# A change to a kernel

A Trainium2 kernel in Tile for eight cores. Each change is traced through the code before it is run; then its result is given, and at the end why.

## The inputs

From the reference program:

~~~python
D_MODEL = 2048
BATCH = 1
SEQ = 256
DEPTH = 1
PLE_DIM = 256
EPS = 1e-6
SSM_EXPAND = 2
D_INNER = SSM_EXPAND * D_MODEL
SSM_HEAD_DIM = 64
SSM_HEADS = D_INNER // SSM_HEAD_DIM
SSM_GROUPS = 8
HEADS_PER_GROUP = SSM_HEADS // SSM_GROUPS
D_STATE = 128
CONV_WIDTH = 4
CHUNK = 128
CONV_DIM = D_INNER + 2 * SSM_GROUPS * D_STATE
D_POOL = D_MODEL
POOL_WINDOWS = (2, 4, 8, 16)
POOL_GROUPS = len(POOL_WINDOWS)
POOL_GROUP_DIM = D_POOL // POOL_GROUPS
D_FF = ((8 * D_MODEL // 3 + 255) // 256) * 256
IN_PROJ_DIM = D_INNER + CONV_DIM + SSM_HEADS + D_POOL + 2 * D_MODEL
kernel_name = "hybrid_ssd_pool_gated_block"
_drawn_inputs = setup_float32
def setup_float32(seed: int = 0) -> dict:
    key = jax.random.key(0)
    ks = jax.random.split(key, 24)
    f32 = jnp.float32
    def nrm(k, shape, scale):
        return jax.random.normal(k, shape, f32) * scale
    def gain(k, shape):
        return 1.0 + 0.1 * jax.random.normal(k, shape, f32)
    dt0 = jnp.exp(jax.random.uniform(ks[5], (DEPTH, SSM_HEADS), f32, math.log(1e-3), math.log(1e-1)))
    dt_bias = dt0 + jnp.log(-jnp.expm1(-dt0))
    a_log = jnp.log(jax.random.uniform(ks[6], (DEPTH, SSM_HEADS), f32, 1.0, 16.0))
    return {
        "x": nrm(ks[0], (BATCH, SEQ, D_MODEL), 1.0),
        "p": nrm(ks[1], (DEPTH, BATCH, SEQ, PLE_DIM), 1.0),
        "w_in": nrm(ks[2], (DEPTH, D_MODEL, IN_PROJ_DIM), D_MODEL ** -0.5),
        "conv_w": nrm(ks[3], (DEPTH, CONV_WIDTH, CONV_DIM), CONV_WIDTH ** -0.5),
        "conv_b": nrm(ks[4], (DEPTH, CONV_DIM), 0.02),
        "dt_bias": dt_bias,
        "a_log": a_log,
        "d_skip": gain(ks[7], (DEPTH, SSM_HEADS)),
        "ssm_norm_g": gain(ks[8], (DEPTH, D_INNER)),
        "w_ssm_out": nrm(ks[9], (DEPTH, D_INNER, D_MODEL), D_INNER ** -0.5),
        "w_pool_grp": nrm(ks[10], (DEPTH, POOL_GROUPS, POOL_GROUP_DIM, POOL_GROUP_DIM), POOL_GROUP_DIM ** -0.5),
        "pool_scale": gain(ks[11], (DEPTH, D_POOL)),
        "w_pool_out": nrm(ks[12], (DEPTH, D_POOL, D_MODEL), D_POOL ** -0.5),
        "w_mix_out": nrm(ks[13], (DEPTH, D_MODEL, D_MODEL), D_MODEL ** -0.5),
        "g_pre_mix": gain(ks[14], (DEPTH, D_MODEL)),
        "g_post_mix": gain(ks[15], (DEPTH, D_MODEL)),
        "g_pre_ffn": gain(ks[16], (DEPTH, D_MODEL)),
        "g_post_ffn": gain(ks[17], (DEPTH, D_MODEL)),
        "w_ffn_in": nrm(ks[18], (DEPTH, D_MODEL, 2 * D_FF), D_MODEL ** -0.5),
        "w_ffn_out": nrm(ks[19], (DEPTH, D_FF, D_MODEL), D_FF ** -0.5),
        "w_ple_proj": nrm(ks[20], (DEPTH, PLE_DIM, D_MODEL), PLE_DIM ** -0.5),
        "w_ple_gate": nrm(ks[21], (DEPTH, D_MODEL, D_MODEL), D_MODEL ** -0.5),
    }
def setup_float32(seed=0):
    import zlib
    import numpy as np
    out = dict(_drawn_inputs(seed))
    spreads = {}
    factors = {'conv_b': 3.431}
    for name, (base, spread) in spreads.items():
        noise = np.random.default_rng([zlib.crc32(name.encode()), seed]).standard_normal(out[name].shape)
        drawn = base * np.exp(spread * noise) if base else spread * noise
        out[name] = __import__('jax').numpy.asarray(drawn.astype(out[name].dtype))
    for name, factor in factors.items():
        out[name] = (out[name] * factor).astype(out[name].dtype)
    return out
def setup_inputs():
    return {k: jnp.asarray(v).astype(jnp.bfloat16) for k, v in setup_float32(0).items()}
~~~

## The kernel

This version passes the check below. Parts that the changes do not touch are left out, as marked.

~~~python
import ml_dtypes
import numpy as np
import concourse.bass as bass
from concourse import mybir
BF = mybir.dt.bfloat16
F32 = mybir.dt.float32
ALU = mybir.AluOpType
ACT = mybir.ActivationFunctionType
ENG = mybir.EngineType
GROUPS = [list(range(8))]
EPS = 1e-6
NEG = -1.0e30
# ... lines 13 to 15 left out
        "w_ssm_out": (None, None, m),
        "w_pool_out": (None, None, m),
        "w_mix_out": (None, m, None),
        "w_ffn_out": (None, m, None),
        "w_ple_gate": (None, None, m),
        "w_ple_proj": (None, None, m),
    }
def pool_matrices():
    t = np.arange(256)[None, :]
    s = np.arange(256)[:, None]
    ms = []
    for w in (2, 4, 8, 16):
        m = ((s <= t) & (s > t - w)) / np.minimum(t + 1, w).astype(np.float64)
        m = m - (s == t)
        ms.append(m)
    return np.stack(ms).astype(np.float32).astype(ml_dtypes.bfloat16)
def kernel(tc, ins, outs):
    nc = tc.nc
    out = outs[0]
    ds = bass.ds
    x = ins["x"][0]
    with (
        tc.sbuf_pool(name="cst", bufs=1) as cst,
        tc.sbuf_pool(name="wts", bufs=1) as wts,
        tc.sbuf_pool(name="act", bufs=1) as act,
        tc.sbuf_pool(name="tmp", bufs=2) as tmp,
        tc.psum_pool(name="psa", bufs=1) as psa,
        tc.manual_schedule(engines={ENG.PE, ENG.Activation, ENG.DVE, ENG.SP}),
    ):
        rA = act.tile([128, 4096], BF, name="rA")
# ... lines 46 to 66 stand in the diff
        pat = {"ag": dict(repeat="R p f -> S p R f"), "a2a": dict(rearrange="R p S f -> S p R f")}[kind]
        inc = cc.remote_dma_broadcast_einops(dst_t, src_ap, remote_sem=s, **pat)
        cc.wait_inc(s, inc, acquire=[dst_t])
    def mmtile(shape, dt=F32, name="mm"):
        return psa.tile(shape, dt, name=name, tag="mm", bufs=4)
    def sptile(shape, dt=F32, name="sp"):
        return psa.tile(shape, dt, name=name, tag="sp", bufs=2)
    def cptile(shape, dt=F32, name="cp"):
        return psa.tile(shape, dt, name=name, tag="cp", bufs=2)
    def k1(shape, dt, name):
        return tmp.tile(shape, dt, name=name, tag="k1", bufs=7)
    def k2(shape, dt, name):
        return tmp.tile(shape, dt, name=name, tag="k2", bufs=7)
    def k4(shape, dt, name):
        return tmp.tile(shape, dt, name=name, tag="k4", bufs=3)
    def region(t, i, n):
        return t[:, i * 8 * n:(i + 1) * 8 * n].rearrange("p (r f) -> p r f", r=8)
    pall = region(W, 0, 1024)
# ... lines 85 to 94 stand in the diff
    onef = cst.tile([128, 128], F32, name="onef")
    msk = cst.tile([128, 128], BF, name="msk")
    sel = cst.tile([72, 8, 128], BF, name="sel")
    epst = cst.tile([128, 1], F32, name="epst")
# ... lines 99 to 110 stand in the diff
    G.affine_select(msk[:], msk[:], pattern=[[1, 128]], compare_op=ALU.is_ge, fill=NEG,
                    base=0, channel_multiplier=-1)
    G.memset(sel[:], 0.0)
    for q in range(3):
        s_ = sel[32 * q:32 * q + 8]
        G.memset(s_, 1.0)
        G.affine_select(s_, s_, pattern=[[-1, 8], [0, 128]], compare_op=ALU.is_equal, fill=0.0,
# ... lines 118 to 127 stand in the diff
        step = min(width, 256)
        for i in range(0, width, step):
            sync.dma_start(out=t[:, :, i:i + step], in_=w_in[:, :, ds(pid * width + (base + i), step)])
# ... lines 131 to 153 stand in the diff
    w_b, w_c = w_bc[:, 0], w_bc[:, 1]
    w_u = load_in("w_u", 10304, 256)
    mtab = nc.inline_tensor(pool_matrices(), name="pool_windows")
    m_sb = cst.tile([128, 2, 256], BF, name="m_sb")
    sync.dma_start(
        out=m_sb[:],
        in_=mtab[:].rearrange("g (a p) t -> g p a t", p=128)[ds(pid // 2, 1)].rearrange("g p a t -> (g p) a t"),
    )
    w_grp = wts.tile([128, 2, 512], BF, name="w_grp")
    sync.dma_start(
        out=w_grp[:],
        in_=ins["w_pool_grp"][0].rearrange("g (h c p) d -> (g h) p c d", h=2, p=128)[ds(pid, 1)]
        .rearrange("g p c d -> (g p) c d"),
    )
# ... lines 168 to 173 stand in the diff
        tc.add_manual_dep(ld.ins, name, SYNC, reason="pace")
    def paced(dst, src):
        ld = sync.dma_start(out=dst, in_=src)
        if len(chain) >= 3:
            pace_after(ld, chain[-3])
# ... lines 179 to 186 stand in the diff
    sync.dma_start(out=pt[:], in_=ins["p"][0, 0].rearrange("(a p) k -> p a k", p=128))
    w_po = wts.tile([128, 16, 256], BF, name="w_po", tag="w_bc")
    pov = ins["w_pool_out"][0].rearrange("(c p) n -> p c n", p=128)
    for i in range(2):
        paced(w_po[:, 8 * i:8 * i + 8], pov[:, 8 * i:8 * i + 8])
    w_so = wts.tile([128, 32, 256], BF, name="w_so", tag="w_x")
    sov = ins["w_ssm_out"][0].rearrange("(c p) n -> p c n", p=128)
    for i in range(4):
        paced(w_so[:, 8 * i:8 * i + 8], sov[:, 8 * i:8 * i + 8])
    w_mx = wts.tile([128, 2, 2048], BF, name="w_mx", tag="w_u")
    mxv = ins["w_mix_out"][0].rearrange("(c p) n -> p c n", p=128)
    for i in range(2):
        paced(w_mx[:, i], mxv[:, i])
    w_f = W[:].rearrange("p (c n) -> p c n", c=16)
    fv = ins["w_ffn_in"][0].rearrange("(c p) n -> p c n", p=128)
    def load_f(cuts):
        for lo, hi in zip(cuts, cuts[1:]):
            ks = slice(lo, hi)
            paced(w_f[:, ks, 0:704], fv[:, ks, ds(pid * 704, 704)])
# ... lines 206 to 212 stand in the diff
    w_pg = wts.tile([128, 16, 256], BF, name="w_pg", tag="w_gp")
    def load_fo(after):
        for i in range(4):
            ld = paced(w_o1[:, i], fo[128 * i:128 * i + 128, :])
            if i == 0:
                pace_after(ld, after)
        paced(w_o2[:, 0], fo[512:640, :])
        paced(w_o2[0:64, 1], fo[640:704, :])
        V.memset(w_o2[64:128, 1], 0.0)
    def load_pg(after):
        pgv = ins["w_ple_gate"][0].rearrange("(c p) n -> p c n", p=128)
        for i in range(2):
            ld = paced(w_pg[:, 8 * i:8 * i + 8], pgv[:, 8 * i:8 * i + 8])
            if i == 0:
                pace_after(ld, after)
    def rsq(dst, src, scale, lname):
        l = tmp.tile(list(dst.shape), F32, name=lname)
        A.activation(l[:], src, ACT.Ln, scale=scale, bias=epst[:])
        A.activation(dst, l[:], ACT.Exp, scale=-0.5)
    def sigmoid(e, src):
        A.activation(e, src, ACT.Exp, scale=-1.0)
        A.activation(e, e, ACT.Ln, bias=1.0)
        A.activation(e, e, ACT.Exp, scale=-1.0)
# ... lines 236 to 242 stand in the diff
    g_pre = act.tile([128, 16], F32, name="g_pre")
    V.tensor_copy(g_pre[:], gps_[:])
    ss = act.tile([128, 4], F32, name="ss")
    sst = act.tile([128, 2], F32, name="sst")
    rx = act.tile([128, 2], F32, name="rx")
    junk = k4([128, 2, 1024], BF, "junk")
    xn = k4([128, 2048], BF, "xn0"), k4([128, 2048], BF, "xn1")
    for a in range(2):
        A.activation(junk[:, 0], xt[:, a, 0:1024], ACT.Square, accum_out=ss[:, 2 * a:2 * a + 1])
        V.scalar_tensor_tensor(junk[:, 1], xt[:, a, 1024:2048], 1.0, xt[:, a, 1024:2048], op0=ALU.mult,
                               op1=ALU.mult, accum_out=ss[:, 2 * a + 1:2 * a + 2])
        V.tensor_tensor(sst[:, a:a + 1], ss[:, 2 * a:2 * a + 1], ss[:, 2 * a + 1:2 * a + 2], ALU.add)
# ... lines 255 to 261 stand in the diff
        for g4 in range(4):
            for c in range(4):
                k = 4 * g4 + c
                T.transpose(tps[g4][:, c, tk], xn[a][:, k * 128:(k + 1) * 128], idb[:])
        for g4 in range(4):
            if (a, g4) in ((0, 1), (0, 3), (1, 1)):
                for c in range(4):
                    k = 4 * g4 + c
                    A.activation(gx[:, k, tk], tps[g4][:, c, tk], ACT.Copy, scale=g_pre[:, k:k + 1])
# ... lines 271 to 276 stand in the diff
    px = [mmtile([128, 2, 256], name="pj")]
    proj(px[0][:, 0], w_x, 0)
    dps = cptile([128, 2, 8], name="dps")
    for a in range(2):
        for k in range(16):
            T.matmul(dps[:, a], lhsT=gx[:, k, a * 128:(a + 1) * 128], rhs=w_dt[:, k], start=k == 0, stop=k == 15)
    ab = act.tile([128, 8], F32, name="ab")
    A.activation(ab[:], hp[:, 1, :], ACT.Exp)
    dv = act.tile([128, 2, 8], F32, name="dv")
    V.tensor_tensor(dv[:], dps[:], hp[:, 0, :].unsqueeze(1).to_broadcast([128, 2, 8]), ALU.add)
    da = act.tile([128, 2, 8], F32, name="da")
    A.activation(da[:], dv[:], ACT.Abs)
    A.activation(da[:], da[:], ACT.Exp, scale=-1.0)
    A.activation(da[:], da[:], ACT.Ln, bias=1.0)
    dt = act.tile([128, 2, 8], F32, name="dt")
    V.scalar_tensor_tensor(dt[:], dv[:], 0.0, da[:], op0=ALU.max, op1=ALU.add)
    dta = act.tile([128, 2, 8], F32, name="dta")
    V.scalar_tensor_tensor(dta[:], dt[:], -1.0, ab[:].unsqueeze(1).to_broadcast([128, 2, 8]), op0=ALU.mult,
                           op1=ALU.mult)
    cv = act.tile([128, 6, 256], BF, name="cv")
    accs = {}
    def conv_taps(ch, ps):
        wk = ([pc[:, 4 * k + ch:4 * k + ch + 1] for k in range(4)] if ch < 4 else
              [pc[:, 16 + 4 * (ch - 4) + k:17 + 4 * (ch - 4) + k] for k in range(4)])
        acc = k1([128, 256], F32, "acc")
        accs[ch] = acc
        A.activation(acc[:], ps, ACT.Identity, scale=wk[3], bias=pc[:, 24 + ch:25 + ch])
        for s in (1, 2, 3):
            V.scalar_tensor_tensor(acc[:, s:256], ps[:, 0:256 - s], wk[3 - s], acc[:, s:256],
                                   op0=ALU.mult, op1=ALU.add)
    def conv_silu(ch):
# ... lines 308 to 324 stand in the diff
    cum = k1([8, 256], F32, "cum")
    V.tensor_tensor_scan(cum[:], one8[:], cps[:], 0.0, ALU.mult, ALU.add)
    c1 = k1([8, 256], F32, "c1")
    c2 = k1([8, 256], F32, "c2")
    hi1 = k1([8, 256], BF, "hi1")
    V.tensor_copy(spl[0:8], cum[:])
    V.tensor_tensor(c1[:], cum[:], spl[0:8], ALU.subtract)
    V.tensor_copy(hi1[:], c1[:])
# ... lines 333 to 338 stand in the diff
        ps = cptile([128, 2, 256], name="cum0")
        for q in range(2):
            h = 2 * hh + q
            T.matmul(ps[:, q], lhsT=sel[:, h], rhs=spl[:], start=True, stop=False, skip_group_check=True)
            T.matmul(ps[:, q, 0:128], lhsT=idb[:], rhs=msk[:], start=False, stop=True, skip_group_check=True)
        for q in range(2):
            h = 2 * hh + q
            A.activation(dec0[:, h], ps[:, q], ACT.Exp, bias=ncum[:, 0, h:h + 1])
    def decay1(hh):
        ps = cptile([128, 4, 128], name="cum1")
        for q in range(4):
            h = 4 * hh + q
            T.matmul(ps[:, q], lhsT=sel[:, h], rhs=spl[:, 128:256], start=True, stop=False)
            T.matmul(ps[:, q], lhsT=idb[:], rhs=msk[:], start=False, stop=True)
        for q in range(4):
            h = 4 * hh + q
# ... lines 355 to 394 stand in the diff
        sigmoid(e[:], ps[:])
# ... lines 396 to 401 stand in the diff
                 skip_group_check=True)
        T.matmul(plp[:, c, 128:256], lhsT=ut[:, 1, c * 128:(c + 1) * 128], rhs=m_sb[:, 1, 128:256],
# ... lines 404 to 425 stand in the diff
    xtp = sptile([128, 2, 512], BF, name="xtp")
    for a in range(2):
        for c in range(4):
            T.transpose(xtp[:, a, c * 128:(c + 1) * 128], cv[:, c, a * 128:(a + 1) * 128], idb[:])
    xdt = k2([128, 2, 8, 64], BF, "xdt")
# ... lines 431 to 438 stand in the diff
    for a in range(2):
        tk = slice(128 * a, 128 * a + 128)
        ps = sptile([128, 4, 128], name="yps")
        yps.append(ps)
        for c in range(4):
            T.matmul(ps[:, c], lhsT=dg[:, c], rhs=cv[:, c, tk], start=c == 0, stop=False, skip_group_check=True)
        for c in range(4):
            for hh in range(2):
                h = 2 * c + hh
                pr = slice(64 * hh, 64 * hh + 64)
                T.matmul(ps[pr, c], lhsT=xdt[:, 0, h], rhs=dec0[:, h, tk], start=False, stop=a == 0,
                         skip_group_check=True)
                if a == 1:
                    T.matmul(ps[pr, c], lhsT=xdt[:, 1, h], rhs=dec1[:, h], start=False, stop=True,
                             skip_group_check=True)
# ... lines 454 to 460 stand in the diff
        ysq.append(q)
    def ynorm(a):
        ps = cptile([128, 128], name="yss")
        for c in range(4):
            T.matmul(ps[:], lhsT=oneb[:], rhs=ysq[a][:, c], start=c == 0, stop=c == 3)
        ry = k1([128, 128], F32, "ry")
# ... lines 467 to 474 stand in the diff
        e = k2([128, 2, 256], F32, nm)
        for q in range(2):
            proj(ps[:, q], w, 128 * q)
            yield
        sigmoid(e[:], ps[:])
        eg.append(e)
        yield
    g1 = gate(w_gp, "egp")
    next(g1)
    ynorm(0)
# ... lines 485 to 492 stand in the diff
        for g in range(4):
            V.tensor_tensor(pv[:, g, 0, :, tk], pv[:, g, 0, :, tk], pv[:, g, 1, :, tk], ALU.add)
    pairsum(0)
# ... lines 496 to 525 stand in the diff
            V.tensor_copy(o, i)
    m1s = []
    def pool_out(h):
        tk = slice(128 * h, 128 * h + 128)
        ps = mmtile([128, 2, 128], name="pop")
        for q in range(2):
            for k in range(16):
                T.matmul(ps[:, q], lhsT=w_po[:, k, q * 128:(q + 1) * 128], rhs=pv[:, k // 4, 0, k % 4, tk],
                         start=k == 0, stop=k == 15)
        m1 = k1([128, 2, 128], F32, "m1")
        mul(m1[:], egp[:, :, tk], ps[:])
        m1s.append(m1)
    def ssm_mix(h, fill=()):
        fill = iter(fill)
# ... lines 540 to 606 stand in the diff
    pool_out(0)
    pairsum(1)
    ssm_mix(0)
    pool_out(1)
# ... lines 611 to 617 stand in the diff
    def ffn_in(h, fill=()):
        fill = iter(fill)
        hv = ha[h].rearrange("p r (c t) -> p c r t", t=16)
        hid = hids[h]
        for m in range(6):
            gps = mmtile([128, 2, 128], name="gup")
            for q in range(2 if m < 5 else 1):
                c0 = 128 * m if q == 0 else 768 + 128 * m
                for k in KO:
                    T.matmul(gps[:, q], lhsT=w_f[:, k, c0:c0 + 128], rhs=hv[:, k], start=k == KO[0],
                             stop=k == KO[-1])
            if m > 0:
                next(fill, None)
            n = 128 if m < 5 else 64
            e = tmp.tile([128, 128], F32, name="fe")
            sigmoid(e[0:n], gps[0:n, 0])
# ... lines 634 to 705 stand in the diff
~~~

## The check

Each version is built for the chip and then run in the instruction-level simulator with its race detector on. The run must end, and the outputs must be finite and agree with the reference within bounds. A version can fail by a data race, a semaphore race, a deadlock, NaN or inf, wrong values, a read of memory that it has not written, or a refusal by the build. The simulator fills memory that was never written with NaN and refuses most reads of bytes that still belong to an earlier tile. Tile gives a tile its slot at its first write; tiles of one tag take their slots in the order in which the code first writes them, while other ready work may be reordered; a deadlock over slots is found when the kernel is built.

## Change 1, to the kernel above

~~~diff
--- before.py
+++ after.py
@@ -46,21 +46,19 @@
         rB = act.tile([128, 4096], BF, name="rB")
         rC = act.tile([128, 8192], BF, name="rC")
         W = act.tile([128, 16 * 1408], BF, name="W")
-        xt = rA[:].rearrange("p (a n) -> p a n", a=2)
+        xt = W[:, 12288:16384].rearrange("p (a n) -> p a n", a=2)
         gpr = act.tile([16, 128], BF, name="gpr")
         nc.scalar.dma_start(out=gpr[:], in_=ins["g_pre_mix"][0].rearrange("(c p) -> c p", p=128))
         for a in range(2):
             for i in range(2):
                 nc.sync.dma_start(out=xt[:, a, 1024 * i:1024 * i + 1024],
                                   in_=x[a * 128:(a + 1) * 128, 1024 * i:1024 * i + 1024])
-        pid = nc.sync.partition_id()
-        pid_v = nc.vector.partition_id()
-        pid_a = nc.scalar.partition_id()
         shared = [rA[:], rB[:], rC[:], W[:, 0:8192]]
-        with tc.collective(replica_groups=GROUPS, shared_outs=shared, sems=13) as cc:
-            body(tc, nc, ins, out, ds, pid, pid_v, pid_a, cst, wts, act, tmp, psa, rA, rB, rC, W, xt, gpr, cc)
-def body(tc, nc, ins, out, ds, pid, pid_v, pid_a, cst, wts, act, tmp, psa, rA, rB, rC, W, xt, gpr, cc):
-    V, A, T = nc.vector, nc.scalar, nc.tensor
+        with tc.collective(replica_groups=GROUPS, shared_outs=shared, sems=16) as cc:
+            body(tc, nc, ins, out, ds, cst, wts, act, tmp, psa, rA, rB, rC, W, xt, gpr, cc)
+def body(tc, nc, ins, out, ds, cst, wts, act, tmp, psa, rA, rB, rC, W, xt, gpr, cc):
+    V, A, T, G = nc.vector, nc.scalar, nc.tensor, nc.gpsimd
+    A.preload_act_table_set("natural_log_exp_and_others")
     sem = iter(cc.sems)
     def xchg(dst_t, src_ap, kind):
         s = next(sem)
@@ -85,10 +83,6 @@
     yall = [region(rC, h, 512) for h in range(2)]
     rm = [region(rA, h, 256) for h in range(2)]
     ha = [region(rB, h, 256) for h in range(2)]
-    rf = [region(rC, h, 256) for h in range(2)]
-    xa = [region(rC, 2 + h, 256) for h in range(2)]
-    og = [region(rA, h, 256) for h in range(2)]
-    G = nc.gpsimd
     idf = cst.tile([128, 128], F32, name="idf")
     idb = cst.tile([128, 128], BF, name="idb")
     oneb = cst.tile([128, 128], BF, name="oneb")
@@ -99,12 +93,26 @@
     V.memset(oneb[:], 1.0)
     V.memset(epst[:], EPS)
     V.memset(onef[:], 1.0)
+    G.affine_select(idb[:], oneb[:], pattern=[[-1, 128]], compare_op=ALU.is_equal, fill=0.0,
+                    base=0, channel_multiplier=1)
+    pidg = G.partition_id()
+    prm = act.tile([30, 128], BF, name="prm")
+    prn = act.tile([56, 128], BF, name="prn")
+    hp = act.tile([128, 3, 8], BF, name="hp")
+    cw = ins["conv_w"][0]
+    cb_ = ins["conv_b"][0]
+    for i, nm in enumerate(("dt_bias", "a_log")):
+        G.dma_start(out=hp[:, i, :], in_=ins[nm][0][ds(pidg * 8, 8)].partition_broadcast(128))
+    G.dma_start(out=prm[0:16, :].rearrange("(k c) p -> k c p", k=4),
+                in_=cw[:, ds(pidg * 512, 512)].rearrange("k (c p) -> k c p", p=128))
+    for i in range(2):
+        G.dma_start(out=prm[16 + 4 * i:20 + 4 * i, :], in_=cw[:, ds(pidg * 128 + 4096 + 1024 * i, 128)])
+    G.dma_start(out=prm[24:28, :], in_=cb_[ds(pidg * 512, 512)].rearrange("(c p) -> c p", p=128))
+    G.dma_start(out=prm[28:30, :], in_=cb_[4096:6144].rearrange("(b n) -> b n", b=2)[:, ds(pidg * 128, 128)])
     spl = act.tile([72, 256], BF, name="spl")
     V.memset(spl[:], 0.0)
     one8 = act.tile([8, 256], F32, name="one8")
     V.memset(one8[:], 1.0)
-    G.affine_select(idb[:], oneb[:], pattern=[[-1, 128]], compare_op=ALU.is_equal, fill=0.0,
-                    base=0, channel_multiplier=1)
     G.affine_select(idf[:], onef[:], pattern=[[-1, 128]], compare_op=ALU.is_equal, fill=0.0,
                     base=0, channel_multiplier=1)
     G.memset(msk[:], 0.0)
@@ -118,10 +126,7 @@
                         base=0, channel_multiplier=1)
     sync = nc.sync
     x = ins["x"][0]
-    hp = act.tile([128, 3, 8], BF, name="hp")
-    for i, nm in enumerate(("dt_bias", "a_log")):
-        A.dma_start(out=hp[:, i, :], in_=ins[nm][0][ds(pid_a * 8, 8)].partition_broadcast(128))
-    A.preload_act_table_set("natural_log_exp_and_others")
+    pid = sync.partition_id()
     w_in = ins["w_in"][0].rearrange("(c p) n -> p c n", p=128)
     def load_in(name, base, width, tag=None):
         t = wts.tile([128, 16, width], BF, name=name, tag=tag or name)
@@ -131,23 +136,6 @@
         return t
     w_dt = load_in("w_dt", 10240, 8)
     w_x = load_in("w_x", 4096, 512)
-    prm = act.tile([86, 128], BF, name="prm")
-    cw = ins["conv_w"][0]
-    cb_ = ins["conv_b"][0]
-    def prow(r0, n, src):
-        sync.dma_start(out=prm[r0:r0 + n, :], in_=src)
-    for k in range(4):
-        prow(4 * k, 4, cw[k, ds(pid * 512, 512)].rearrange("(c p) -> c p", p=128))
-    prow(24, 4, cb_[ds(pid * 512, 512)].rearrange("(c p) -> c p", p=128))
-    for i in range(2):
-        prow(16 + 4 * i, 4, cw[:, ds(pid * 128 + 4096 + 1024 * i, 128)])
-    prow(28, 2, cb_[4096:6144].rearrange("(b n) -> b n", b=2)[:, ds(pid * 128, 128)])
-    prow(30, 4, ins["ssm_norm_g"][0][ds(pid * 512, 512)].rearrange("(c p) -> c p", p=128))
-    prow(34, 4, ins["pool_scale"][0].rearrange("(g n) -> g n", g=4)[ds(pid // 2, 1), :]
-         .rearrange("g (c p) -> (g c) p", p=128))
-    for i, nm in enumerate(("g_post_mix", "g_pre_ffn", "g_post_ffn")):
-        prow(38 + 16 * i, 16, ins[nm][0].rearrange("(c p) -> c p", p=128))
-    sync.dma_start(out=hp[:, 2, :], in_=ins["d_skip"][0][ds(pid * 8, 8)].partition_broadcast(128))
     w_bc = wts.tile([128, 2, 16, 128], BF, name="w_bc")
     for i in range(2):
         sync.dma_start(out=w_bc[:, i], in_=w_in[:, :, ds(pid * 128 + 8192 + 1024 * i, 128)])
@@ -168,6 +156,14 @@
     w_z = load_in("w_z", 0, 512)
     w_gp = load_in("w_gp", 14400, 256)
     w_gs = load_in("w_gs", 12352, 256)
+    def prow(r0, n, src):
+        sync.dma_start(out=prn[r0:r0 + n, :], in_=src)
+    prow(0, 4, ins["ssm_norm_g"][0][ds(pid * 512, 512)].rearrange("(c p) -> c p", p=128))
+    prow(4, 4, ins["pool_scale"][0].rearrange("(g n) -> g n", g=4)[ds(pid // 2, 1), :]
+         .rearrange("g (c p) -> (g c) p", p=128))
+    for i, nm in enumerate(("g_post_mix", "g_pre_ffn", "g_post_ffn")):
+        prow(8 + 16 * i, 16, ins[nm][0].rearrange("(c p) -> c p", p=128))
+    sync.dma_start(out=hp[:, 2, :], in_=ins["d_skip"][0][ds(pid * 8, 8)].partition_broadcast(128))
     chain = []
     SYNC = mybir.DependencyInfo(mybir.DependencyClass.Sync, mybir.DependencyReason.DATA)
     def pace_after(ld, name):
@@ -179,8 +175,8 @@
         chain.append(ld.ins.name)
         return ld
     xm = k4([32, 2048], BF, "xm")
-    for h in range(2):
-        sync.dma_start(out=xm[16 * h:16 * h + 16, :], in_=x[ds(pid * 16 + 128 * h, 16), :])
+    for r0, n, base in ((0, 16, 0), (16, 8, 128), (24, 8, 192)):
+        sync.dma_start(out=xm[r0:r0 + n, :], in_=x[ds(pid * n + base, n), :])
     w_pp = wts.tile([128, 2, 256], BF, name="w_pp")
     sync.dma_start(out=w_pp[:], in_=ins["w_ple_proj"][0].rearrange("(c p) n -> p c n", p=128))
     pt = act.tile([128, 2, 256], BF, name="pt")
@@ -206,7 +202,6 @@
             paced(w_f[:, ks, 768:1408], fv[:, ks, ds(pid * 704 + 5632, 640)])
         ks = slice(cuts[0], cuts[-1])
         paced(w_f[:, ks, 704:768], fv[:, ks, ds(pid * 704 + 5632 + 640, 64)])
-    load_f((6, 8, 11, 14, 16))
     fo = ins["w_ffn_out"][0]
     w_o1 = wts.tile([128, 4, 2048], BF, name="w_o1", tag="w_z")
     w_o2 = wts.tile([128, 2, 2048], BF, name="w_o2", tag="w_gs")
@@ -236,7 +231,7 @@
     def mul(dst, a, b):
         V.tensor_tensor(dst, a, b, ALU.mult)
     wm = sptile([128, 128], name="wm")
-    for i in range(75):
+    for i in range(60):
         T.matmul(wm[:], lhsT=oneb[:], rhs=oneb[:], start=True, stop=True)
     gps_ = cptile([128, 16], BF, name="gpps")
     T.transpose(gps_[:], gpr[:], idb[0:16, 0:16])
@@ -255,7 +250,7 @@
         rsq(rx[:, a:a + 1], sst[:, a:a + 1], 1.0 / 2048, f"l{a}")
     for a in range(2):
         V.tensor_scalar(xn[a][:], xt[:, a], rx[:, a:a + 1], None, op0=ALU.mult)
-    gx = rB[:].rearrange("p (c t) -> p c t", c=16)
+    gx = W[:, 8192:12288].rearrange("p (c t) -> p c t", c=16)
     tps = [mmtile([128, 4, 256], BF, name="tp") for _ in range(4)]
     for a in range(2):
         tk = slice(128 * a, 128 * a + 128)
@@ -271,6 +266,7 @@
             else:
                 V.tensor_tensor(gx[:, 4 * g4:4 * g4 + 4, tk], tps[g4][:, :, tk],
                                 g_pre[:, 4 * g4:4 * g4 + 4].unsqueeze(2).to_broadcast([128, 4, 128]), ALU.mult)
+    load_f((9, 11, 13, 16))
     def proj(ps, w, c0):
         for k in range(16):
             T.matmul(ps, lhsT=w[:, k, c0:c0 + 128], rhs=gx[:, k], start=k == 0, stop=k == 15)
@@ -308,17 +304,11 @@
         e = k1([128, 256], F32, "ce")
         sigmoid(e[:], accs[ch][:])
         mul(cv[:, ch], e[:], accs[ch][:])
-    pps = cptile([128, 86], BF, name="pps")
-    T.transpose(pps[:], prm[:], idb[0:86, 0:86])
-    pc = act.tile([128, 86], F32, name="pc")
+    proj(px[0][:, 1], w_x, 128)
+    pps = cptile([128, 30], BF, name="pps")
+    T.transpose(pps[:], prm[:], idb[0:30, 0:30])
+    pc = act.tile([128, 30], F32, name="pc")
     V.tensor_copy(pc[:], pps[:])
-    G_POST, G_FPRE, G_FPOST = (pc[:, 38 + 16 * i:54 + 16 * i] for i in range(3))
-    dcol = act.tile([128, 4], F32, name="dcol")
-    V.tensor_copy(dcol[0:64, :], hp[0:64, 2, 0::2])
-    V.tensor_copy(dcol[64:128, :], hp[64:128, 2, 1::2])
-    dg = act.tile([128, 4, 128], BF, name="dg")
-    proj(px[0][:, 1], w_x, 128)
-    conv_taps(0, px[0][:, 0])
     cps = cptile([8, 256], name="cps")
     for a in range(2):
         T.transpose(cps[:, a * 128:(a + 1) * 128], dta[:, a], idf[:])
@@ -333,6 +323,7 @@
     V.tensor_copy(spl[32:40], c1[:])
     V.tensor_tensor(c2[:], c1[:], hi1[:], ALU.subtract)
     V.tensor_copy(spl[64:72], c2[:])
+    conv_taps(0, px[0][:, 0])
     dec0 = k4([128, 8, 256], BF, "dec0")
     dec1 = k2([128, 8, 128], BF, "dec1")
     def decay0(hh):
@@ -355,40 +346,39 @@
             A.activation(dec1[:, h], ps[:, q], ACT.Exp, bias=ncum[:, 1, h:h + 1])
     px.append(mmtile([128, 2, 256], name="pj"))
     proj(px[1][:, 0], w_x, 256)
-    conv_taps(1, px[0][:, 1])
     nps = cptile([128, 2, 8], name="nps")
     for a in range(2):
         T.transpose(nps[:, a], cum[:, a * 128:(a + 1) * 128], idf[0:8, 0:8])
     ncum = act.tile([128, 2, 8], F32, name="ncum")
     V.tensor_scalar(ncum[:], nps[:], -1.0, None, op0=ALU.mult)
+    conv_taps(1, px[0][:, 1])
+    proj(px[1][:, 1], w_x, 384)
     decay0(0)
-    proj(px[1][:, 1], w_x, 384)
     conv_silu(0)
+    conv_taps(2, px[1][:, 0])
     conv_silu(1)
-    conv_taps(2, px[1][:, 0])
-    decay0(1)
     px.append(mmtile([128, 2, 256], name="pj"))
     proj(px[2][:, 0], w_b, 0)
     conv_taps(3, px[1][:, 1])
-    decay0(2)
+    decay0(1)
     conv_silu(2)
     proj(px[2][:, 1], w_c, 0)
     conv_taps(4, px[2][:, 0])
-    decay0(3)
+    decay0(2)
     conv_silu(3)
     conv_taps(5, px[2][:, 1])
     ups = mmtile([128, 2, 256], name="ups")
+    ut = k1([128, 2, 256], BF, "ut")
     for a in range(2):
         for k in range(16):
             T.matmul(ups[:, a], lhsT=gx[:, k, a * 128:(a + 1) * 128], rhs=w_u[:, k], start=k == 0, stop=k == 15)
         if a == 0:
-            decay1(0)
+            decay0(3)
             conv_silu(4)
         else:
-            decay1(1)
+            A.copy(ut[:], ups[:])
+            decay1(0)
             conv_silu(5)
-    ut = k1([128, 2, 256], BF, "ut")
-    A.copy(ut[:], ups[:])
     sz = k2([128, 4, 256], BF, "sz")
     def zsilu(i, ps):
         e = k2([128, 2, 256], F32, "ze")
@@ -396,6 +386,18 @@
         mul(sz[:, 2 * i:2 * i + 2], e[:], ps[:])
     pz = [mmtile([128, 2, 256], name="pj")]
     proj(pz[0][:, 0], w_z, 0)
+    ppn = cptile([128, 56], BF, name="ppn")
+    T.transpose(ppn[:], prn[:], idb[0:56, 0:56])
+    pn = act.tile([128, 56], F32, name="pn")
+    V.tensor_copy(pn[:], ppn[:])
+    G_POST, G_FPRE, G_FPOST = (pn[:, 8 + 16 * i:24 + 16 * i] for i in range(3))
+    dcol = act.tile([128, 4], F32, name="dcol")
+    V.tensor_copy(dcol[0:64, :], hp[0:64, 2, 0::2])
+    V.tensor_copy(dcol[64:128, :], hp[64:128, 2, 1::2])
+    dg = act.tile([128, 4, 128], BF, name="dg")
+    for c in range(4):
+        V.tensor_scalar(dg[:, c], idb[:], dcol[:, c:c + 1], None, op0=ALU.mult)
+    decay1(1)
     plp = sptile([128, 2, 256], name="plp")
     for c in range(2):
         T.matmul(plp[:, c], lhsT=ut[:, 0, c * 128:(c + 1) * 128], rhs=m_sb[:, 0], start=True, stop=False,
@@ -404,22 +406,22 @@
                  start=False, stop=True, skip_group_check=True)
     pld = k1([128, 2, 256], BF, "pld")
     A.copy(pld[:], plp[:])
+    proj(pz[0][:, 1], w_z, 128)
     cbp = sptile([128, 384], name="cbp")
     T.matmul(cbp[:, 0:256], lhsT=cv[:, 4, 0:128], rhs=cv[:, 5, :], start=True, stop=True)
     T.matmul(cbp[:, 256:384], lhsT=cv[:, 4, 128:256], rhs=cv[:, 5, 128:256], start=True, stop=True)
     cbs = k1([128, 384], BF, "cbs")
     V.tensor_copy(cbs[:], cbp[:])
-    V.tensor_tensor(dec0[:], dec0[:], cbs[:, 0:256].unsqueeze(1).to_broadcast([128, 8, 256]), ALU.mult)
-    V.tensor_tensor(dec1[:], dec1[:], cbs[:, 256:384].unsqueeze(1).to_broadcast([128, 8, 128]), ALU.mult)
-    proj(pz[0][:, 1], w_z, 128)
     psrc = k2([128, 4, 256], BF, "psrc")
     pmx = [sptile([128, 2, 256], name="pmx") for _ in range(2)]
     for d in range(4):
         for c in range(2):
             T.matmul(pmx[d // 2][:, d % 2], lhsT=w_grp[:, c, d * 128:(d + 1) * 128], rhs=pld[:, c],
                      start=c == 0, stop=c == 1)
-        A.activation(psrc[:, d], pmx[d // 2][:, d % 2], ACT.Copy, scale=pc[:, 34 + d:35 + d])
+        A.activation(psrc[:, d], pmx[d // 2][:, d % 2], ACT.Copy, scale=pn[:, 4 + d:5 + d])
     xchg(pall, psrc[:].rearrange("p d t -> p (d t)"), "ag")
+    V.tensor_tensor(dec0[:], dec0[:], cbs[:, 0:256].unsqueeze(1).to_broadcast([128, 8, 256]), ALU.mult)
+    V.tensor_tensor(dec1[:], dec1[:], cbs[:, 256:384].unsqueeze(1).to_broadcast([128, 8, 128]), ALU.mult)
     zsilu(0, pz[0])
     pz.append(mmtile([128, 2, 256], name="pj"))
     proj(pz[1][:, 0], w_z, 256)
@@ -431,8 +433,6 @@
     V.tensor_tensor(
         xdt[:].rearrange("p a h q -> p (a h) q"), xtp[:].rearrange("p a (h q) -> p (a h) q", q=64),
         dt[:].rearrange("p a h -> p (a h)").unsqueeze(2).to_broadcast([128, 16, 64]), ALU.mult)
-    for c in range(4):
-        V.tensor_scalar(dg[:, c], idb[:], dcol[:, c:c + 1], None, op0=ALU.mult)
     proj(pz[1][:, 1], w_z, 384)
     zsilu(1, pz[1])
     yps = []
@@ -454,7 +454,7 @@
     y2, ysq = [], []
     for a in range(2):
         t = k2([128, 4, 128], F32, "y2")
-        V.tensor_tensor(t[:], yps[a][:], sz[:, :, 128 * a:128 * a + 128], ALU.mult)
+        mul(t[:], yps[a][:], sz[:, :, 128 * a:128 * a + 128])
         y2.append(t)
         q = k1([128, 4, 128], BF, "ysq")
         A.activation(q[:], t[:], ACT.Square)
@@ -467,8 +467,14 @@
         rsq(ry[:], ps[:], 1.0 / 512, "ly")
         ysrc = k1([128, 4, 128], BF, "ysrc")
         for c in range(4):
-            V.scalar_tensor_tensor(ysrc[:, c], y2[a][:, c], pc[:, 30 + c:31 + c], ry[:], op0=ALU.mult, op1=ALU.mult)
+            V.scalar_tensor_tensor(ysrc[:, c], y2[a][:, c], pn[:, c:c + 1], ry[:], op0=ALU.mult, op1=ALU.mult)
         xchg(yall[a], ysrc[:].rearrange("p d t -> p (d t)"), "ag")
+    ptp = cptile([128, 2, 256], BF, name="ptp")
+    for c in range(2):
+        for a in range(2):
+            T.transpose(ptp[:, c, a * 128:(a + 1) * 128], pt[:, a, c * 128:(c + 1) * 128], idb[:])
+    ptt = k1([128, 2, 256], BF, "ptt")
+    V.tensor_copy(ptt[:], ptp[:])
     eg = []
     def gate(w, nm):
         ps = mmtile([128, 2, 256], name="pj")
@@ -485,8 +491,14 @@
     next(g1)
     ynorm(1)
     next(g1)
+    load_f((6, 9))
     g2 = gate(w_gs, "egs")
     next(g2)
+    xmp = cptile([128, 16, 32], BF, name="xmp")
+    for c in range(16):
+        T.transpose(xmp[:, c], xm[:, c * 128:(c + 1) * 128], idb[0:32, 0:32])
+    xmt = act.tile([128, 16, 32], F32, name="xmt")
+    A.copy(xmt[:], xmp[:])
     pv = pall.rearrange("p (g two) (d t) -> p g two d t", two=2, t=256)
     def pairsum(h):
         tk = slice(128 * h, 128 * h + 128)
@@ -496,30 +508,18 @@
     next(g2)
     next(g2)
     egp, egs = eg
-    xmp = sptile([128, 16, 32], BF, name="xmp")
-    for c in range(16):
-        T.transpose(xmp[:, c], xm[:, c * 128:(c + 1) * 128], idb[0:32, 0:32])
-    xmt = act.tile([128, 16, 32], F32, name="xmt")
-    A.copy(xmt[:], xmp[:])
-    ptp = sptile([128, 2, 256], BF, name="ptp")
-    for c in range(2):
-        for a in range(2):
-            T.transpose(ptp[:, c, a * 128:(a + 1) * 128], pt[:, a, c * 128:(c + 1) * 128], idb[:])
-    ptt = k1([128, 2, 256], BF, "ptt")
-    A.copy(ptt[:], ptp[:])
     ple = act.tile([128, 2, 256], F32, name="ple")
-    pep = sptile([128, 2, 256], name="pep")
+    pep = cptile([128, 2, 256], name="pep")
     for q in range(2):
         for k in range(2):
             T.matmul(pep[:, q], lhsT=w_pp[:, k, q * 128:(q + 1) * 128], rhs=ptt[:, k], start=k == 0, stop=k == 1)
-    A.copy(ple[:, :, 0:128], pep[:, :, 0:128])
-    A.activation(ple[:, :, 128:256], pep[:, :, 128:256], ACT.Copy, scale=0.5)
+    A.activation(ple[:], pep[:], ACT.Copy, scale=0.5)
     mg = act.tile([128, 2, 256], BF, name="mg")
-    def scatter_src(nm):
-        return k4([128, 8, 16, 16], BF, nm)
-    def evac_scatter(dst_, c0, ps, eng):
+    def scatter_src(nm, tn=16):
+        return k4([128, 8, 16, tn], BF, nm)
+    def evac_scatter(dst_, c0, ps, eng, tn=16):
         o = dst_[:].rearrange("p s c t -> p c s t")[:, c0:c0 + 4]
-        i = ps[:].rearrange("p c (s t) -> p c s t", t=16)
+        i = ps[:].rearrange("p c (s t) -> p c s t", t=tn)
         if eng == 0:
             A.copy(o, i)
         else:
@@ -540,67 +540,70 @@
         tk = slice(128 * h, 128 * h + 128)
         ya = yall[h].rearrange("p r (c t) -> p (r c) t", t=128)
         ps = mmtile([128, 2, 128], name="sop")
+        m2 = k1([128, 2, 128], F32, "m2")
         for q in range(2):
             for k in range(32):
                 T.matmul(ps[:, q], lhsT=w_so[:, k, q * 128:(q + 1) * 128], rhs=ya[:, k], start=k == 0, stop=k == 31)
-            if q == 0:
-                next(fill, None)
-        m2 = k1([128, 2, 128], F32, "m2")
-        mul(m2[:], egs[:, :, tk], ps[:])
-        V.tensor_tensor(mg[:, :, tk], m2[:], m1s[h][:], ALU.add)
-        next(fill, None)
+                if (q, k) in ((0, 31), (1, 19)):
+                    next(fill, None)
+            mul(m2[:, q], egs[:, q, tk], ps[:, q])
+            o, i0, i1 = mg[:, q, tk], m2[:, q], m1s[h][:, q]
+            if h == 1:
+                o = o.rearrange("p (s j t) -> p j s t", j=2, t=8)
+                i0 = i0.rearrange("p (j s t) -> p j s t", j=2, t=8)
+                i1 = i1.rearrange("p (j s t) -> p j s t", j=2, t=8)
+            V.tensor_tensor(o, i0, i1, ALU.add)
         src = scatter_src("ms")
         for c4 in range(4):
             pm = mmtile([128, 4, 128], name="mxp")
-            for q in range(4):
+            order = [(q, k) for k in range(2) for q in range(4)]
+            for q, k in order:
                 n = 4 * c4 + q
-                for k in range(2):
-                    T.matmul(pm[:, q], lhsT=w_mx[:, k, n * 128:(n + 1) * 128], rhs=mg[:, k, tk],
-                             start=k == 0, stop=k == 1)
+                T.matmul(pm[:, q], lhsT=w_mx[:, k, n * 128:(n + 1) * 128], rhs=mg[:, k, tk],
+                         start=q == 0 and k == 0, stop=k == 1, skip_group_check=True)
             evac_scatter(src, 4 * c4, pm, c4 % 2)
-            if c4 == 1:
-                next(fill, None)
+            next(fill, None)
         xchg(rm[h], src[:].rearrange("p s c t -> p s (c t)"), "a2a")
-    def b16(r):
-        return r[:].unsqueeze(1).to_broadcast([128, 16, 16])
-    def gb(g):
-        return g.unsqueeze(2).to_broadcast([128, 16, 16])
-    def sumsq(src_ap, nm):
-        sq = tmp.tile([128, 16, 16], BF, name=nm + "q", tag="sq")
+    def bt(r, tn):
+        return r[:].unsqueeze(1).to_broadcast([128, 16, tn])
+    def gb(g, tn):
+        return g.unsqueeze(2).to_broadcast([128, 16, tn])
+    def sumsq(src_ap, nm, tn):
+        sq = tmp.tile([128, 16, tn], BF, name=nm + "q", tag="sq")
         A.activation(sq[:], src_ap, ACT.Square)
         return sq
-    def rms(sq, nm):
-        ps = cptile([128, 16], name=nm + "s")
+    def rms(sq, nm, tn):
+        ps = cptile([128, tn], name=nm + "s")
         for c in range(16):
             T.matmul(ps[:], lhsT=oneb[:], rhs=sq[:, c], start=c == 0, stop=c == 15)
-        r = tmp.tile([128, 16], F32, name="rs")
+        r = tmp.tile([128, tn], F32, name="rs", tag="rs")
         rsq(r[:], ps[:], 1.0 / 2048, "ls")
         return r
-    def partials(recv, nm):
-        ps = sptile([128, 16, 16], name=nm + "p")
+    def partials(recv, nm, tn):
+        ps = sptile([128, 16, tn], name=nm + "p")
         for r in range(8):
             T.matmul(ps[:].rearrange("p c t -> p (c t)"), lhsT=idb[:], rhs=recv[:, r], start=r == 0, stop=r == 7)
         return ps
     x1 = []
     marks = {}
     def mix_in(h):
-        ps = partials(rm[h], f"mx{h}")
-        sq = sumsq(ps[:], f"mx{h}")
+        ps = partials(rm[h], f"mx{h}", 16)
+        sq = sumsq(ps[:], f"mx{h}", 16)
         t = k1([128, 16, 16], F32, "mxt")
-        V.tensor_tensor(t[:], ps[:], gb(G_POST), ALU.mult)
+        V.tensor_tensor(t[:], ps[:], gb(G_POST, 16), ALU.mult)
         yield
-        r1 = rms(sq, f"mx{h}")
-        V.tensor_tensor(t[:], t[:], b16(r1), ALU.mult)
+        r1 = rms(sq, f"mx{h}", 16)
+        V.tensor_tensor(t[:], t[:], bt(r1, 16), ALU.mult)
         o = act.tile([128, 16, 16], F32, name=f"x1{h}")
         V.tensor_tensor(o[:], t[:], xmt[:, :, 16 * h:16 * h + 16], ALU.add)
         x1.append(o)
-        sq = sumsq(o[:], f"fq{h}")
+        sq = sumsq(o[:], f"fq{h}", 16)
         t2 = k1([128, 16, 16], F32, "hg")
-        V.tensor_tensor(t2[:], o[:], gb(G_FPRE), ALU.mult)
+        V.tensor_tensor(t2[:], o[:], gb(G_FPRE, 16), ALU.mult)
         yield
-        r2 = rms(sq, f"fq{h}")
-        hs = tmp.tile([128, 16, 16], BF, name="hs")
-        i = V.tensor_tensor(hs[:], t2[:], b16(r2), ALU.mult)
+        r2 = rms(sq, f"fq{h}", 16)
+        hs = tmp.tile([128, 16, 16], BF, name="hs", tag="hs")
+        i = V.tensor_tensor(hs[:], t2[:], bt(r2, 16), ALU.mult)
         marks[h] = i.ins.name
         xchg(ha[h], hs[:].rearrange("p c t -> p (c t)"), "ag")
         yield
@@ -611,7 +614,7 @@
     load_f((0, 3, 6))
     ssm_mix(1, mix_in(0))
     load_fo(marks[0])
-    KO = list(range(6, 16)) + list(range(6))
+    KO = list(range(9, 16)) + list(range(6, 9)) + list(range(6))
     hids = [act.tile([128, 6, 128], BF, name=f"hid{h}") for h in range(2)]
     for h in range(2):
         V.memset(hids[h][64:128, 5], 0.0)
@@ -634,72 +637,94 @@
             sg = tmp.tile([128, 128], F32, name="sg")
             mul(sg[0:n], e[0:n], gps[0:n, 0])
             u = gps[:, 1] if m < 5 else gps[64:128, 0]
-            V.tensor_tensor(hid[0:n, m], sg[0:n], u, ALU.mult)
-    def ffn_out(h, fill=()):
+            mul(hid[0:n, m], sg[0:n], u)
+    parts = ((0, 0, 16), (1, 0, 8), (1, 8, 8))
+    rf, xa, og = [], [], []
+    for i, (h, t0, tn) in enumerate(parts):
+        off = (0, 2048, 3072)[i]
+        n = 16 * tn
+        rf.append(rC[:, off:off + 8 * n].rearrange("p (r f) -> p r f", r=8))
+        xa.append(rC[:, 4096 + off:4096 + off + 8 * n].rearrange("p (r f) -> p r f", r=8))
+        oo = (0, 2048, 2048)[i]
+        og.append((rA if i < 2 else rB)[0:8 * tn, oo:oo + 2048].rearrange("p (r f) -> p r f", r=8))
+    def ffn_out(p, fill=()):
+        h, t0, tn = parts[p]
         fill = iter(fill)
         hid = hids[h]
-        src = scatter_src("fs")
+        src = scatter_src("fs", tn)
         for c4 in range(4):
-            pm = mmtile([128, 4, 128], name="fop")
+            pm = mmtile([128, 4, 8 * tn], name="fop")
             for q in range(4):
                 n = 4 * c4 + q
                 for k in range(6):
                     w = w_o1[:, k] if k < 4 else w_o2[:, k - 4]
-                    T.matmul(pm[:, q], lhsT=w[:, n * 128:(n + 1) * 128], rhs=hid[:, k], start=k == 0, stop=k == 5)
-            evac_scatter(src, 4 * c4, pm, c4 % 2)
-            if c4 > 0:
-                next(fill, None)
-        xchg(rf[h], src[:].rearrange("p s c t -> p s (c t)"), "a2a")
-    def ffn_norm(h):
-        ps = partials(rf[h], f"ff{h}")
-        sq = sumsq(ps[:], f"ff{h}")
-        t = k1([128, 16, 16], F32, "fft")
-        V.tensor_tensor(t[:], ps[:], gb(G_FPOST), ALU.mult)
+                    rhs = hid[:, k].rearrange("p (r t) -> p r t", t=16)[:, :, t0:t0 + tn]
+                    T.matmul(pm[:, q], lhsT=w[:, n * 128:(n + 1) * 128], rhs=rhs, start=k == 0, stop=k == 5)
+            evac_scatter(src, 4 * c4, pm, c4 % 2, tn)
+            next(fill, None)
+        xchg(rf[p], src[:].rearrange("p s c t -> p s (c t)"), "a2a")
+    def ffn_norm(p):
+        h, t0, tn = parts[p]
+        ps = partials(rf[p], f"ff{p}", tn)
+        sq = sumsq(ps[:], f"ff{p}", tn)
+        t = k1([128, 16, tn], F32, "fft")
+        V.tensor_tensor(t[:], ps[:], gb(G_FPOST, tn), ALU.mult)
         yield
-        r = rms(sq, f"ff{h}")
-        V.tensor_tensor(t[:], t[:], b16(r), ALU.mult)
-        o = tmp.tile([128, 16, 16], BF, name="hs")
-        V.tensor_tensor(o[:], t[:], x1[h][:], ALU.add)
-        xchg(xa[h], o[:].rearrange("p c t -> p (c t)"), "ag")
+        r = rms(sq, f"ff{p}", tn)
+        V.tensor_tensor(t[:], t[:], bt(r, tn), ALU.mult)
+        o = tmp.tile([128, 16, tn], BF, name="xo", tag="hs")
+        V.tensor_tensor(o[:], t[:], x1[h][:, :, t0:t0 + tn], ALU.add)
+        xchg(xa[p], o[:].rearrange("p c t -> p (c t)"), "ag")
         yield
-    def final(h, fill=()):
+    pid_v = V.partition_id()
+    def final(p, fill=(), tanh=True):
+        h, t0, tn = parts[p]
+        n = 8 * tn
+        base = 128 * h + n * (p == 2)
         fill = iter(fill)
-        xv = xa[h].rearrange("p r (c t) -> p c r t", t=16)
-        gps = mmtile([128, 2, 128], name="pgp")
-        xc = tmp.tile([128, 2, 8, 16], BF, name="xc")
+        xv = xa[p].rearrange("p r (c t) -> p c r t", t=tn)
+        gps = mmtile([128, 2, n], name="pgp")
+        xc = tmp.tile([128, 2, 8, tn], BF, name="xc")
         V.tensor_copy(xc[:], xv[:, ds(pid_v * 2, 2)])
-        ot = tmp.tile([128, 2, 128], BF, name="ott")
-        th = k1([128, 2, 128], F32, "th")
-        xp = sptile([128, 256], BF, name="xp")
-        os_ = tmp.tile([128, 256], BF, name="os_")
+        ot = tmp.tile([128, 2, n], BF, name="ott")
+        th = k1([128, 2, n], F32, "th")
+        xp = sptile([n, 256], BF, name="xp")
+        os_ = tmp.tile([n, 256], BF, name="os_")
         for q in range(2):
             for k in range(16):
                 T.matmul(gps[:, q], lhsT=w_pg[:, k, q * 128:(q + 1) * 128], rhs=xv[:, k], start=k == 0, stop=k == 15)
             next(fill, None)
-            if h == 0:
+            pl = ple[:, q, base:base + n]
+            if tanh:
+                A.activation(th[:, q], gps[:, q], ACT.Tanh, scale=0.5)
+                V.scalar_tensor_tensor(th[:, q], th[:, q], 1.0, pl, op0=ALU.add, op1=ALU.mult)
+            else:
                 sigmoid(th[:, q], gps[:, q])
-                mul(th[:, q], th[:, q], ple[:, q, 128 * h:128 * h + 128])
-            else:
-                A.activation(th[:, q], gps[:, q], ACT.Tanh, scale=0.5)
-                V.scalar_tensor_tensor(th[:, q], th[:, q], 1.0, ple[:, q, 128 * h:128 * h + 128], op0=ALU.add,
-                                       op1=ALU.mult)
+                V.scalar_tensor_tensor(th[:, q], th[:, q], 2.0, pl, op0=ALU.mult, op1=ALU.mult)
             V.tensor_tensor(ot[:, q], th[:, q], xc[:, q].rearrange("p r t -> p (r t)"), ALU.add)
         for q in range(2):
             T.transpose(xp[:, q * 128:(q + 1) * 128], ot[:, q], idb[:])
         A.copy(os_[:], xp[:])
-        xchg(og[h], os_[:], "ag")
-    def store(h):
-        nc.sync.dma_start(out=out[0, 128 * h:128 * h + 128, :], in_=og[h].rearrange("p r n -> p (r n)"))
+        xchg(og[p], os_[:], "ag")
+    def store(p):
+        h, t0, tn = parts[p]
+        base = 128 * h + 8 * tn * (p == 2)
+        nc.sync.dma_start(out=out[0, base:base + 8 * tn, :], in_=og[p].rearrange("p r n -> p (r n)"))
     ffn_in(0, mix_in(1))
     load_pg(marks[1])
     ffn_in(1)
     ffn_out(0)
-    f0 = ffn_norm(0)
-    ffn_out(1, f0)
-    f1 = ffn_norm(1)
-    final(0, f1)
-    next(f1, None)
+    ffn_out(1)
+    f0, f1, f2 = (ffn_norm(p) for p in range(3))
+    next(f0)
+    ffn_out(2, f0)
+    next(f1)
+    final(0, f1, tanh=False)
+    next(f2)
+    next(f2)
     A.preload_act_table_set("exp_and_others")
     store(0)
     final(1)
     store(1)
+    final(2)
+    store(2)
~~~

### Trace

1. Hunks in order.
- xt moves from rA to W[:, 12288:16384]; sems goes from 13 to 16; pid values move and the table preload comes earlier.
- rf, xa and og leave the top of body. G issues the dt_bias and a_log loads into hp and the prm loads; prm shrinks to 30 rows and prn has 56.
- xm is filled in three row groups. The early load_f is removed; warm-up drops to 60 matmuls.
- gx moves from rB to W[:, 8192:12288]; load_f((9, 11, 13, 16)) follows the transposes.
- Conv, decay, ut, dg and cbs are reordered. ptp and xmp use tag cp and move.
- load_f((6, 9)) lands between g1 and g2.
- ssm_mix permutes half 1, and the mxp start flags change. The FFN tail splits into parts of 16, 8 and 8 tokens per core.

2. Semaphores. xchg does `next(sem)` once per call: pall 1, yall 2, rm 2, ha 2, rf 3, xa 3, og 3. The total is 16, equal to `sems=16`.

3. Token layout of half 1. xm rows 16:24 hold x[128+8·pid ...] and rows 24:32 hold x[192+8·pid ...]. In ssm_mix(1), column s·16+j·8+t of mg takes token 64j+8s+t of the half, since o uses "p (s j t)" and i0 uses "p (j s t)". For core 3, j=1, column 56 takes token 88, i.e. row 216 = 192+24, which is xm row 24 on core 3. Part 1 uses t0=0, base 128; part 2 uses t0=8, base 192. The layouts agree.

4. mxp start flag. `start=q == 0 and k == 0`, with order k outer and q inner. The tile is 4·128 fp32 = 2048 bytes, one bank. The first matmul clears the bits of the whole bank over all four quadrants. Matmuls q=1..3 at k=0 meet clear bits and overwrite, then k=1 adds. The Trainium skill's PSUM page gives this idiom for disjoint columns. Values are right.

5. Parameter columns. prn rows 0:4 are the ssm norm, 4:8 pool_scale, 8:56 three gains of 16. Reads are pn[:, c], pn[:, 4+d] and pn[:, 8+16i:24+16i], all matching. hp[:, 2] is written by sync before dcol reads it. prm rows 0:16, 16:24, 24:28 and 28:30 are all written by G before the transpose.

6. Tail buffers. rf[1] is rC[:, 2048:3072] and rf[2] is rC[:, 3072:4096]; the xa parts lie 4096 higher. og[2] is rB[0:64, 2048:4096], which was ha[1]. Can a peer still be reading ha[1] when og[2] arrives? A sender reaches `xchg(og[2])` only after xa[2], which needs rf[2] from every core, and each core sends that after hids[1] was computed from ha[1]. The exchange chain closes it.

7. Generators and tables. next(f0) runs to the first yield; ffn_out(2, f0) advances f0 through rms and xchg. final(0, f1) does the same for f1, and next(f2) runs twice before `preload_act_table_set("exp_and_others")`. No Ln follows it, since final(1) and final(2) use Tanh. ple holds half for all columns, and the sigmoid path multiplies by 2.0.

8. xt in W against the first load. w_f is "p (c n)" with c=16, so row k spans columns 1408k to 1408(k+1). Rows 9..15 start at 12672. They overlap xt (12288:16384) but not gx (ending at 12288). The two `V.tensor_scalar(xn[a][:], xt[:, a], ...)` reads, and the statistics, precede load_f((9, 11, 13, 16)) in the code, so the load waits for them.

9. gx in W against load_f((6, 9)). Rows 6, 7, 8 span 8448:12672. gx chunk k sits at 8192+256k to 8448+256k. Chunk 0 ends at 8448 and survives; chunks 1 to 15 (8448:12288) are all overwritten. Is every gx reader earlier in the code? Readers are proj (w_x, w_b, w_c, w_z), dps and ups, all earlier, then the gates. g1 has run `next(g1)` three times, which covers both of its projections. g2 comes after:
`load_f((6, 9))`
`g2 = gate(w_gs, "egs")`
`next(g2)`.
A generator body runs only at next, and the printed body calls `proj(ps[:, q], w, 128 * q)`, which reads `rhs=gx[:, k]`. First trip q=0 and second trip q=1 both stand after the load.

10. Can an order save it? Tile derives dependencies from the code order. The load waits for g1's reads, and g2's matmuls then wait for the load, because they read bytes it wrote. PE and SP are also listed in manual_schedule, so their code order stays. No hang follows: the loads issued ahead of it on SP reuse slots of w_bc, w_x and w_u, whose last readers come before g2. The read is ordered and initialised, so it is neither a race nor NaN.

11. What g2 computes. For k=1..15 the moving operand is w_ffn_in data with spread about 2048^-0.5 = 0.022, in place of normalised activations near 1. The projection falls from about unit size to about 0.25, dominated by the one intact chunk, so sigmoid gives values near 0.5. `mul(m2[:, q], egs[:, q, tk], ps[:, q])` gates the whole SSM branch with this. In the kernel before the change, gx lived in rB, so the weight loads into W could not touch it.

12. Remaining W uses. load_f((0, 3, 6)) covers 0:8448, pall and gx chunk 0; it is printed after pairsum(1) and pool_out(1), and after g2. KO uses 9..15, 6..8, 0..5, all loaded. Nothing new appears.

13. Forecast: the exchanges, layout and PSUM flags hold. The certain fault is load_f((6, 9)) placed before both of g2's projections: on every schedule that keeps the code's dependencies, 15 of 16 gx chunks are FFN weights when the SSM gate is projected. The output should be finite and wrong on all cores, with no earlier refusal in the printed lines.

Verdict before the run: it gives wrong values (chance of passing: 5 in 100).

### Result

The version read memory that it had not written, or went out of bounds.

~~~text
concourse.bass_interp.WorkerFailure: Worker process crashed during simulation: 1 (exit code 1), 2 (exit code 1), 3 (exit code 1), 4 (exit code 1), 5 (exit code 1), 6 (exit code 1), 7 (exit code 1), 8 (exit code 1)
Worker 1 raised ValueError: prm_138: access pattern [[512, 4], [1, 512]] at element offset 0, with 2-byte elements, spans bytes [0, 1024) of each partition, counted from the tensor's first byte there, but the tensor's bytes there are [0, 256). On trn2 a run past the end does not wrap into the next partition: it lands on whatever is allocated after the tensor in the same one. Keep the access inside the tensor, or allocate one tensor that covers the whole range
(The other workers' errors are in this exception's `raised`, and on stderr.)
~~~

## Trying a fix

The message names prm. One row is 128 two-byte elements, the [0, 256) bytes. The changed G load views `prm[0:16, :]` as `"(k c) p -> k c p"`: k steps 4 rows, or 512 elements, and the contiguous c and p fold into a run of 512. That is [[512, 4], [1, 512]], whose run spans 1024 bytes in one partition, because only the leading dimension selects partitions. A repair must keep partitions in one leading dimension; here each k gets its own load into `prm[4 * k:4 * k + 4, :]`, as before the change. The other printed prm and prn loads take plain row ranges. Separately, steps 9 to 11 hold: `load_f((6, 9))` overwrites `gx` before g2's projections, so it must follow both.

~~~diff
--- before.py
+++ after.py
@@ -104,6 +104,7 @@
     for i, nm in enumerate(("dt_bias", "a_log")):
         G.dma_start(out=hp[:, i, :], in_=ins[nm][0][ds(pidg * 8, 8)].partition_broadcast(128))
-    G.dma_start(out=prm[0:16, :].rearrange("(k c) p -> k c p", k=4),
-                in_=cw[:, ds(pidg * 512, 512)].rearrange("k (c p) -> k c p", p=128))
+    for k in range(4):
+        G.dma_start(out=prm[4 * k:4 * k + 4, :],
+                    in_=cw[k, ds(pidg * 512, 512)].rearrange("(c p) -> c p", p=128))
     for i in range(2):
         G.dma_start(out=prm[16 + 4 * i:20 + 4 * i, :], in_=cw[:, ds(pidg * 128 + 4096 + 1024 * i, 128)])
@@ -492,5 +493,4 @@
     ynorm(1)
     next(g1)
-    load_f((6, 9))
     g2 = gate(w_gs, "egs")
     next(g2)
@@ -509,4 +509,5 @@
     next(g2)
     egp, egs = eg
+    load_f((6, 9))
     ple = act.tile([128, 2, 256], F32, name="ple")
     pep = cptile([128, 2, 256], name="pep")
~~~

Four loads of four rows fill the same sixteen rows of prm with every run inside its row. Moving load_f((6, 9)) behind the three next(g2) calls lets both SSM gate projections read the intact gx; the pacing chain keeps its order and no tile or semaphore is added. The remaining risk lies in what the early stop hid: the 64-row exchange into og, or races in the split tail. None shows in the printed lines, so passing is likelier than not. Chance of passing: 77 in 100.

The patched version passed the check.

The run confirms that the patched version, with both faults mended, passes; it was not run on a chip. No run tested the `load_f((6, 9))` hunk alone, so its need rests on the code. The patch cures the refused load: all sixteen rows of `prm` are now filled. It gives up the single merged load for four on Pool, and the early place of `load_f((6, 9))` beside the gate projections. The printed lines show no other place to mend.

## Why change 1 failed

The rule stands in the message, and the Trainium skill's DMA page agrees: the partition comes from dim 0 only, and a later dim that steps whole partitions walks on inside the same row. What protected these lines before the change was one `prow(4 * k, 4, ...)` per k, with the partitions in dim 0 alone.

The second fault, found by the code and not shown by a run of its own, has another rule: Tile keeps the order in which the code writes a load and a later read of the same bytes, so the read gets the loaded data. Before the change `gx` lay in `rB`, out of reach of the loads into `W`.

The fault is not the simulator's alone: the skill page records such a transfer on trn2 as building, running and landing in unrelated SBUF bytes. This kernel on a chip: not run.

The trace in hindsight. Step 5 went wrong: "prm rows 0:16, 16:24, 24:28 and 28:30 are all written by G before the transpose." It counted rows and assumed that splitting the partition axis inside one access pattern reaches those rows. Writing out the view's strides against the row length would have shown that the c step is a later dim moving a whole partition: each of the four k blocks would write 768 bytes past `prm`, and the twelve rows meant for c = 1 to 3 would stay unfilled.

Steps 8 to 11 recount correctly. The wrong values that they predict were not run, because the run stopped at the DMA. The patched version does not have that fault: `load_f((6, 9))` now follows all three `next(g2)` calls. Step 13 named only this later fault, and its "no earlier refusal in the printed lines" was false: the `prm` load is refused before the gate is reached.

To carry over. When the SBUF side of a DMA, source or destination, is a rearranged view, write out the view's strides: partitions may step in dim 0 only (a destination walked through a DGE shape register is exempt), and each partition's run must fit the tile's row.
